# A change to a kernel

A Trainium2 kernel in Tile. Each change is traced through the code before it is run; then its result is given, and at the end why.

## The inputs

From the reference program:

~~~python
D_MODEL = 1024
BATCH = 1
SEQ = 2048
DEPTH = 1
CTX_LEN = 256
GRID_W = 64
N_HEADS = 8
HEAD_DIM = 64
D_ATT = N_HEADS * HEAD_DIM
WIN_ROWS_MAX = 8
WIN_COLS = 16
D_CONV = 512
CONV_WIDTH = 31
N_GROUPS = 4
EXPERTS_PER_GROUP = 8
N_EXPERTS = N_GROUPS * EXPERTS_PER_GROUP
TOP_K_IN_GROUP = 2
D_EXPERT = 512
MOE_BLOCK = 128
NORM_EPS = 1e-6
NEG_INF = -1e30
Q0 = 0
K0 = Q0 + D_ATT
V0 = K0 + D_ATT
GLU0 = V0 + D_ATT
GA0 = GLU0 + 2 * D_CONV
GB0 = GA0 + D_MODEL
D_IN = GB0 + D_MODEL
kernel_name = "hybrid_natten_conformer_hmoe_dit"
_drawn_inputs = setup_inputs
def setup_inputs(seed: int = 0) -> dict:
    key = jax.random.key(seed)
    ks = jax.random.split(key, 25)
    L, D = DEPTH, D_MODEL
    def nrm(k, shape, s):
        return jax.random.normal(k, shape, jnp.float32) * s
    return {
        "x": nrm(ks[0], (BATCH, SEQ, D), 1.0),
        "c": nrm(ks[1], (BATCH, D), 1.0),
        "ctx": nrm(ks[2], (BATCH, CTX_LEN, D), 1.0),
        "c_ctx": nrm(ks[3], (D,), 1.0),
        "w_mod": nrm(ks[4], (L, D, 6 * D), 0.5 * D ** -0.5),
        "b_mod": nrm(ks[5], (L, 6 * D), 0.01),
        "norm_mix": 1.0 + nrm(ks[6], (L, D), 0.02),
        "w_in": nrm(ks[7], (L, D, D_IN), D ** -0.5),
        "rpb": nrm(ks[8], (L, N_HEADS, 2 * WIN_ROWS_MAX - 1, 2 * WIN_COLS - 1), 0.1),
        "w_att_out": nrm(ks[9], (L, D_ATT, D), D_ATT ** -0.5),
        "conv_w": nrm(ks[10], (L, CONV_WIDTH, D_CONV), CONV_WIDTH ** -0.5),
        "conv_b": nrm(ks[11], (L, D_CONV), 0.01),
        "conv_ln_g": 1.0 + nrm(ks[12], (L, D_CONV), 0.02),
        "conv_ln_b": nrm(ks[13], (L, D_CONV), 0.01),
        "w_conv_out": nrm(ks[14], (L, D_CONV, D), D_CONV ** -0.5),
        "w_o": nrm(ks[15], (L, D, D), D ** -0.5),
        "norm_ffn": 1.0 + nrm(ks[16], (L, D), 0.02),
        "w_router_group": nrm(ks[17], (L, D, N_GROUPS), D ** -0.5),
        "b_router_group": nrm(ks[18], (L, N_GROUPS), 0.01),
        "w_router_expert": nrm(ks[19], (L, D, N_EXPERTS), D ** -0.5),
        "b_router_expert": nrm(ks[20], (L, N_EXPERTS), 0.01),
        "w_exp_gate": nrm(ks[21], (L, N_EXPERTS, D, D_EXPERT), D ** -0.5),
        "w_exp_up": nrm(ks[22], (L, N_EXPERTS, D, D_EXPERT), D ** -0.5),
        "w_exp_down": nrm(ks[23], (L, N_EXPERTS, D_EXPERT, D), D_EXPERT ** -0.5),
        "final_norm": 1.0 + nrm(ks[24], (D,), 0.02),
    }
def setup_inputs(seed=0):
    import zlib
    import numpy as np
    out = dict(_drawn_inputs(seed))
    spreads = {}
    factors = {'ctx': 3.399,
     'b_mod': 5.087,
     'norm_mix': 8.0,
     'rpb': 8.0,
     'conv_b': 8.0,
     'conv_ln_g': 8.0,
     'conv_ln_b': 8.0,
     'norm_ffn': 4.938,
     'b_router_group': 8.0,
     'b_router_expert': 8.0,
     'final_norm': 2.852}
    for name, (base, spread) in spreads.items():
        noise = np.random.default_rng([zlib.crc32(name.encode()), seed]).standard_normal(out[name].shape)
        drawn = base * np.exp(spread * noise) if base else spread * noise
        out[name] = __import__('jax').numpy.asarray(drawn.astype(out[name].dtype))
    for name, factor in factors.items():
        out[name] = (out[name] * factor).astype(out[name].dtype)
    return out
~~~

## The kernel

This version passes the check below. Parts that the changes do not touch are left out, as marked.

~~~python
from contextlib import ExitStack
import concourse.bass as bass
import concourse.tile as tile
from concourse import mybir
F32 = mybir.dt.float32
F32R = mybir.dt.float32r
BF16 = mybir.dt.bfloat16
I32 = mybir.dt.int32
AF = mybir.ActivationFunctionType
OP = mybir.AluOpType
AX = mybir.AxisListType
PSUM = bass.MemoryType.PSUM
DRAM = bass.MemoryType.DRAM
S, D, CTX = 2048, 1024, 256
H, HD = 8, 64
NE, DE = 32, 512
NCH, CW = 4, 512
CT, NT = 256, 2
SK = S + CTX
TAPS = 31
EPS = 1e-6
BIG = 1e30
def _f(ap):
    return ap.bitcast(F32)
class Net:
    def __init__(self, ctx, tc, I, out, scratch):
        self.ctx, self.tc, self.nc = ctx, tc, tc.nc
        self.I, self.out, self.scratch = I, out, scratch
        nc = tc.nc
        self.V, self.A, self.P, self.T, self.SY = nc.vector, nc.scalar, nc.gpsimd, nc.tensor, nc.sync
    def split(self, hi, lo, src):
        self.A.activation(out=hi, in_=src, func=AF.Copy)
        self.V.tensor_tensor(out=lo, in0=src, in1=_f(hi), op=OP.subtract)
    def rstd(self, pool, ss, n, scale):
        V = self.V
        a = pool.tile([128, n], F32, name="rs_a")
        V.tensor_scalar(out=a, in0=ss, scalar1=scale, scalar2=EPS, op0=OP.mult, op1=OP.add)
        r = pool.tile([128, n], F32, name="rs_r")
        self.A.activation(out=r, in_=a, func=AF.Sqrt)
        y = pool.tile([128, n], F32, name="rs_y")
        V.reciprocal(out=y, in_=r)
        V.tensor_tensor(out=r, in0=y, in1=y, op=OP.mult)
        V.tensor_tensor(out=r, in0=r, in1=a, op=OP.mult)
        V.tensor_scalar(out=r, in0=r, scalar1=-0.5, scalar2=1.5, op0=OP.mult, op1=OP.add)
        V.tensor_tensor(out=y, in0=y, in1=r, op=OP.mult)
        return y
    def constants(self):
        ctx, tc, V, P, SY, I = self.ctx, self.tc, self.V, self.P, self.SY, self.I
        cp = self.cp = ctx.enter_context(tc.tile_pool(name="const", bufs=1))
        diff = cp.tile([128, 128], F32, name="diff")
        P.iota(diff, pattern=[[1, 128]], base=0, channel_multiplier=-1, allow_small_or_imprecise_dtypes=True)
        self.ident = cp.tile([128, 128], F32, name="ident")
        V.tensor_scalar(out=self.ident, in0=diff, scalar1=0.0, scalar2=None, op0=OP.is_equal)
        self.tri = cp.tile([128, 128], BF16, name="tri")
        V.tensor_scalar(out=self.tri, in0=diff, scalar1=0.0, scalar2=None, op0=OP.is_gt)
        self.ones = cp.tile([128, 128], BF16, name="ones")
        V.memset(self.ones, 1.0)
        self.mod = cp.tile([128, 48], F32, name="mod")
        self.modc = cp.tile([128, 16], F32, name="modc")
        self.small = {}
        for n, w in (("norm_mix", 8), ("norm_ffn", 8), ("conv_b", 4), ("conv_ln_g", 4), ("conv_ln_b", 4),
                     ("b_mod", 48)):
            t = cp.tile([128, w], F32, name=n)
            self.nc.scalar.dma_start(out=t, in_=I[n])
            self.small[n] = t
        t = cp.tile([128, 4, TAPS], F32, name="conv_w")
        self.nc.scalar.dma_start(out=t, in_=I["conv_w"])
        self.small["conv_w"] = t
    def mod_tiles(self, pool, jkp, js, scb, with_ctx):
        V, A, P, SY, I = self.V, self.A, self.P, self.SY, self.I
        for j in js:
            w = pool.tile([128, D], F32, name="wmod", bufs=4)
            SY.dma_start(out=w, in_=I["w_mod_t"][j])
            scr = jkp.tile([128, D], F32, name="junk")
            V.scalar_tensor_tensor(out=scr, in0=w, scalar=1.0, in1=scb[:, 0, :], op0=OP.mult, op1=OP.mult,
                                   accum_out=self.mod[:, j:j + 1])
            if with_ctx:
                pr = pool.tile([128, D], F32, name="mprod", bufs=2)
                P.tensor_tensor(out=pr, in0=w, in1=scb[:, 1, :], op=OP.mult)
                A.activation(out=pr, in_=pr, func=AF.Copy, accum_out=self.modc[:, j:j + 1])
    def stage_a(self):
        ctx, tc, nc = self.ctx, self.tc, self.nc
        V, A, P, T, SY, I = self.V, self.A, self.P, self.T, self.SY, self.I
# ... lines 84 to 91 left out
        tpp = st.enter_context(tc.tile_pool(name="tp", bufs=2, space=PSUM))
        pjp = st.enter_context(tc.tile_pool(name="pj", bufs=4, space=PSUM))
        jkp = s3.enter_context(tc.tile_pool(name="jk", bufs=1, space=PSUM))
        xp = s3.enter_context(tc.tile_pool(name="x", bufs=2, side="right"))
        mod, modc, small, ident = self.mod, self.modc, self.small, self.ident
        with tc.tile_pool(name="mod", bufs=1) as mp:
            scb = mp.tile([128, 2, D], F32, name="scb")
            SY.dma_start(out=scb, in_=bass.AP(tensor=I["cc"].tensor, offset=I["cc"].offset,
                                              ap=[[0, 128], [D, 2], [1, D]]))
            A.activation(out=scb, in_=scb, func=AF.Silu)
            self.mod_tiles(mp, jkp, list(range(8, 16)) + list(range(8)), scb, True)
        hp = st.enter_context(tc.tile_pool(name="h", bufs=1))
        hTh, hTl = [], []
        for c in range(NCH):
            hTh.append(hp.tile([128, 8, CW], F32R, name=f"hTh{c}"))
            hTl.append(hp.tile([128, 8, CW], F32R, name=f"hTl{c}"))
        wp = st.enter_context(tc.tile_pool(name="w", bufs=2))
        s2 = ExitStack()
        op = s2.enter_context(tc.tile_pool(name="o", bufs=2))
        cxp = s3.enter_context(tc.tile_pool(name="hc", bufs=1, side="right"))
        hTh.append(cxp.tile([128, 8, CTX], F32R, name="hTh4"))
        hTl.append(cxp.tile([128, 8, CTX], F32R, name="hTl4"))
        AB = {}
        def ab(key, m):
            bm = small["b_mod"]
            a = self.cp.tile([128, 8], F32, name="a1" + key)
            b = self.cp.tile([128, 8], F32, name="b1" + key)
            V.tensor_tensor(out=a, in0=m[:, 8:16], in1=bm[:, 8:16], op=OP.add)
            V.scalar_tensor_tensor(out=a, in0=a, scalar=1.0, in1=small["norm_mix"], op0=OP.add, op1=OP.mult)
            V.tensor_tensor(out=b, in0=m[:, 0:8], in1=bm[:, 0:8], op=OP.add)
            AB[key] = a, b
        def load_chunk(c):
            src, nt, key = (I["x"], 4, "x") if c < NCH else (I["ctx"], 2, "c")
            base = c * 4 if c < NCH else 0
            ss = xp.tile([128, 4], F32, name="ss")
            xs = []
            for t in range(nt):
                x = xp.tile([128, D], F32, name="xt", bufs=4)
                nc.scalar.dma_start(out=x, in_=src[(base + t) * 128:(base + t + 1) * 128, :])
                j = jkp.tile([128, D], F32, name="junk")
                A.activation(out=j, in_=x, func=AF.Square, accum_out=ss[:, t:t + 1])
                xs.append(x)
            return xs, ss, nt, key
        def norm_chunk(c, loaded):
            xs, ss, nt, key = loaded
            a1, b1 = AB[key]
            r = self.rstd(xp, ss[:, :nt], nt, 1.0 / D)
            for t in range(nt):
                V.tensor_scalar(out=xs[t], in0=xs[t], scalar1=r[:, t:t + 1], scalar2=None, op0=OP.mult)
            w = nt * 128
            for k in range(8):
                p = tpp.tile([128, CW], F32, name="tp")
                for t in range(nt):
                    T.transpose(p[:, t * 128:(t + 1) * 128], xs[t][:, k * 128:(k + 1) * 128], ident)
                f = xp.tile([128, CW], F32, name="hf")
                A.activation(out=f[:, :w], in_=p[:, :w], func=AF.Identity, scale=a1[:, k:k + 1], bias=b1[:, k:k + 1])
                V.tensor_copy(out=hTh[c][:, k, :], in_=f[:, :w])
                V.tensor_tensor(out=hTl[c][:, k, :], in0=f[:, :w], in1=_f(hTh[c][:, k, :]), op=OP.subtract)
        def load_w(m):
            f = wp.tile([128, 8, 128], F32, name="wf")
            SY.dma_start(out=f, in_=I["w_in"][m])
            h = wp.tile([128, 8, 128], F32R, name="wh")
            l = wp.tile([128, 8, 128], F32R, name="wl")
            self.split(h, l, f)
            return h, l
        def project(w, c):
            n = CW if c < NCH else CTX
            p = pjp.tile([128, CW], F32, name="pj")
            for k in range(8):
                T.matmul(p[:, :n], w[0][:, k, :], hTh[c][:, k, :], start=(k == 0), stop=False)
                T.matmul(p[:, :n], w[0][:, k, :], hTl[c][:, k, :], start=False, stop=False)
                T.matmul(p[:, :n], w[1][:, k, :], hTh[c][:, k, :], start=False, stop=(k == 7))
            return p[:, :n], n
        def do_qk(dst, i, w, c, scale):
            p, n = project(w, c)
            h = op.tile([128, CW], F32R, name="oh")
            l = op.tile([128, CW], F32R, name="ol")
            if scale == 1.0:
                self.split(h[:, :n], l[:, :n], p)
            else:
                A.activation(out=h[:, :n], in_=p, func=AF.Copy, scale=scale)
                V.scalar_tensor_tensor(out=l[:, :n], in0=p, scalar=scale, in1=_f(h[:, :n]), op0=OP.mult, op1=OP.subtract)
            SY.dma_start(out=dst[0, i, :, c * CW:c * CW + n], in_=_f(h[:, :n]))
            SY.dma_start(out=dst[1, i, :, c * CW:c * CW + n], in_=_f(l[:, :n]))
        def do_v(i, w, c):
            p, n = project(w, c)
            nt = n // 128
            f = xp.tile([128, CW], F32, name="hf")
            A.activation(out=f[:, :n], in_=p, func=AF.Copy)
            q = tpp.tile([128, CW], F32, name="tp")
            for t in range(nt):
                T.transpose(q[:, t * 128:(t + 1) * 128], f[:, t * 128:(t + 1) * 128], ident)
            o = xp.tile([128, 4, 2, 128], F32R, name="vs")
# ... lines 185 to 189 left out
        def pop(n):
            for _ in range(n):
                if filler:
                    filler.pop(0)()
        def conv_block(i, u):
            acc = up.tile([128, S], F32, name="cacc")
            cw = small["conv_w"]
            def tap(t):
                if t == 0:
                    V.tensor_scalar(out=acc, in0=u[:, 0:S], scalar1=cw[:, i, 0:1], scalar2=small["conv_b"][:, i:i + 1],
                                    op0=OP.mult, op1=OP.add)
                else:
                    V.scalar_tensor_tensor(out=acc, in0=u[:, t:t + S], scalar=cw[:, i, t:t + 1], in1=acc,
                                           op0=OP.mult, op1=OP.add)
                if t == TAPS - 1:
                    SY.dma_start(out=self.y_s[i], in_=acc)
            for t in range(TAPS):
                filler.append(lambda t=t: tap(t))
        def do_glu(i, u, wa, wg, c):
            pa, n = project(wa, c)
            pg, _ = project(wg, c)
            g = up.tile([128, CW], F32, name="sg")
            A.activation(out=g, in_=pg, func=AF.Sigmoid)
            V.tensor_tensor(out=u[:, 15 + c * CW:15 + (c + 1) * CW], in0=pa, in1=g, op=OP.mult)
        def do_gate(dst, i, w, c):
            p, n = project(w, c)
            g = up.tile([128, CW], F32, name="sg")
            A.activation(out=g, in_=p, func=AF.Sigmoid)
            SY.dma_start(out=dst[i, :, c * CW:(c + 1) * CW], in_=g)
# ... lines 219 to 238 left out
        up = st.enter_context(tc.tile_pool(name="u", bufs=2, side="right"))
        for i in range(4):
            u = up.tile([128, S + 30], F32, name="u")
# ... lines 242 to 265 left out
    def load_split(self, pool, stage, src, n, name):
        r = []
        for k in range(n):
            f = stage.tile([128, D], F32, name="wstage", bufs=2)
            self.SY.dma_start(out=f, in_=src[:, k, :])
            h = pool.tile([128, D], F32R, name=f"{name}h{k}", bufs=1)
            l = pool.tile([128, D], F32R, name=f"{name}l{k}", bufs=1)
            self.split(h, l, f)
            r.append((h, l))
        return r
    def stage_conv(self):
        ctx, tc, nc = self.ctx, self.tc, self.nc
        V, A, P, T, SY, I = self.V, self.A, self.P, self.T, self.SY, self.I
        self.ycg_s = self.scratch("ycg_s", [8, 128, S], F32)
        ident, small = self.ident, self.small
        with ExitStack() as st:
            wp = st.enter_context(tc.tile_pool(name="cw", bufs=1))
            p = st.enter_context(tc.tile_pool(name="cv", bufs=2))
            sp = st.enter_context(tc.tile_pool(name="csp", bufs=4, space=PSUM))
            tp = st.enter_context(tc.tile_pool(name="ctp", bufs=2, space=PSUM))
            pp = st.enter_context(tc.tile_pool(name="cpp", bufs=2, space=PSUM))
            w = self.load_split(wp, p, I["w_conv"], 4, "wc")
            Z = {}
            def prepare(c):
                y = p.tile([128, 4, CW], F32, name="yt")
                SY.dma_start(out=y, in_=self.y_s[:, :, c * CW:(c + 1) * CW].rearrange("i p n -> p i n"))
                mv = p.tile([128, 4, 2], F32, name="mv")
                ps = []
                for t in range(4):
                    q = sp.tile([128, CW], F32, name="cs")
                    for i in range(4):
                        T.transpose(q[:, i * 128:(i + 1) * 128], y[:, i, t * 128:(t + 1) * 128], ident)
                    b = p.tile([128, 6], F32, name="bn")
# ... lines 299 to 303 left out
                for t in range(4):
                    x = p.tile([128, CW], F32, name="cx", bufs=6)
# ... lines 306 to 308 left out
                zh = p.tile([128, 4, CW], F32R, name="zh")
                zl = p.tile([128, 4, CW], F32R, name="zl")
                for i in range(4):
                    q = tp.tile([128, CW], F32, name="ct")
                    for t in range(4):
                        T.transpose(q[:, t * 128:(t + 1) * 128], xs[t][:, i * 128:(i + 1) * 128], ident)
                    z = p.tile([128, CW], F32, name="z")
# ... lines 316 to 321 left out
            for c in range(NCH):
# ... lines 323 to 325 left out
                for m in range(8):
                    g = p.tile([128, CW], F32, name="cg", bufs=4)
                    nc.scalar.dma_start(out=g, in_=self.gb_s[m, :, c * CW:(c + 1) * CW])
                    q = pp.tile([128, CW], F32, name="co")
# ... lines 330 to 336 left out
    def bias_source(self):
        V, SY, I = self.V, self.SY, self.I
        pd = self.scratch("pd", [H, 15, 128], F32)
        with self.tc.tile_pool(name="bs", bufs=1, side="right") as p:
            r = p.tile([120, 31], F32, name="rp")
            SY.dma_start(out=r, in_=I["rpb"])
            t = p.tile([120, 128], F32, name="rpad")
# ... lines 344 to 351 left out
    def stage_attention(self, ap):
        ctx, tc, nc = self.ctx, self.tc, self.nc
        V, A, P, T, SY, I = self.V, self.A, self.P, self.T, self.SY, self.I
        ident = self.ident
        att = self.att = ap.tile([128, 4, S], F32, name="att")
        with ExitStack() as st:
            hp = st.enter_context(tc.tile_pool(name="ah", bufs=2))
            kp = st.enter_context(tc.tile_pool(name="ak", bufs=1))
            wp = st.enter_context(tc.tile_pool(name="aw", bufs=2))
            sp = st.enter_context(tc.tile_pool(name="as", bufs=2, space=PSUM))
            tp = st.enter_context(tc.tile_pool(name="at", bufs=2, space=PSUM))
            op = st.enter_context(tc.tile_pool(name="ao", bufs=2, space=PSUM))
            ck = kp.tile([128, 64], F32, name="ck")
            P.iota(ck, pattern=[[1, 64]], base=0, channel_multiplier=0, allow_small_or_imprecise_dtypes=True)
            cs = kp.tile([128, 1], F32, name="cs")
# ... lines 367 to 370 left out
            cm = kp.tile([128, 64], F32, name="cm")
            c2 = kp.tile([128, 64], F32, name="c2")
# ... lines 373 to 376 left out
            rm = kp.tile([128, 9], F32, name="rm")
# ... lines 378 to 380 left out
            NP, NPT = 3, 2
            Ps = [kp.tile([128, 7, 128], F32, name=f"P{i}") for i in range(NP)]
            for t in Ps:
                V.memset(t, 0.0)
            PTs = [(kp.tile([128, 8, 256], F32R, name=f"PTh{i}"), kp.tile([128, 8, 256], F32R, name=f"PTl{i}"))
# ... lines 386 to 390 left out
            HS = {}
            def load_head(h):
                b, r = h // 2, (h % 2) * 64
                q = hp.tile([128, S], F32R, name="q")
                kk = hp.tile([128, SK], F32R, name="kk")
                kl = hp.tile([64, SK], F32R, name="kl")
                v = hp.tile([128, SK // 128, 128], F32R, name="v")
# ... lines 398 to 403 left out
                E = hp.tile([128, 14, 64], F32, name="E")
# ... lines 405 to 410 left out
                W = hp.tile([128, 9, 64], F32, name="W")
# ... lines 412 to 415 left out
            def qk(n):
                h, j = divmod(n, 16)
                if j == 0:
                    if h == 0:
                        load_head(0)
                    den[h] = wp.tile([128, 16, 2], F32, name="den", bufs=3)
# ... lines 422 to 425 left out
                s = sp.tile([128, 2, 512], F32, name="s")
# ... lines 427 to 434 left out
                mc = wp.tile([128, 2], F32, name="mc", bufs=4)
                V.tensor_reduce(out=mc[:, 0:1], in_=sf[:, 0:256], op=OP.min, axis=AX.X)
                sb = wp.tile([128, 576], F32, name="sb", bufs=2)
# ... lines 438 to 444 left out
            def trans(n):
# ... lines 446 to 454 left out
                for blocks, i in (([2, 3, 4, 5], b0), (second, i0)):
                    m = len(blocks)
                    t = tp.tile([128, 4, 128], F32, name="t")
# ... lines 458 to 460 left out
            def pv(g):
# ... lines 462 to 469 left out
                o = op.tile([128, 256], F32, name="o")
# ... lines 471 to 478 left out
                w = wp.tile([64, 256], F32, name="ot")
                A.activation(out=w, in_=o[64:128], func=AF.Copy)
                V.tensor_tensor(out=att[r:r + 64, h // 2, gg * 256:(gg + 1) * 256], in0=o[0:64], in1=w, op=OP.add)
            def normalise(b):
                rd = wp.tile([128, 16, 2], F32, name="rd")
# ... lines 484 to 487 left out
                for c in range(NCH):
                    t = tp.tile([128, 4, 128], F32, name="t")
                    rx = wp.tile([128, 4, 2, 64], F32, name="rx")
# ... lines 491 to 495 left out
            N = H * 16
# ... lines 497 to 508 left out
    def mod_rest(self):
        V, A, P, T, SY, I = self.V, self.A, self.P, self.T, self.SY, self.I
        nc, tc, mod, small = self.nc, self.tc, self.mod, self.small
        self.rows = self.scratch("rows", [4, D], F32)
        with ExitStack() as st:
            p = st.enter_context(tc.tile_pool(name="mr", bufs=1))
            scb = p.tile([128, D], F32, name="scb2")
            SY.dma_start(out=scb, in_=I["cc"][0:1, :].to_broadcast([128, D]))
            A.activation(out=scb, in_=scb, func=AF.Silu)
            scr = p.tile([128, D], F32, name="mscr")
            for j in range(16, 48):
                w = p.tile([128, D], F32, name="wmod", bufs=2)
# ... lines 521 to 524 left out
            v4 = p.tile([128, 4, 8], F32, name="v4")
# ... lines 526 to 531 left out
    def stage_out(self):
        ctx, tc, nc = self.ctx, self.tc, self.nc
        V, A, P, T, SY, I = self.V, self.A, self.P, self.T, self.SY, self.I
        sc, ident, att = self.scratch, self.ident, self.att
        self.acc_s = sc("acc_s", [S + 128, D], F32)
        self.h2_s = sc("h2_s", [S + 128, D], F32)
        self.tab_s = sc("tab_s", [S * NE, 2], F32)
        cp = self.cp
        base = self.base = cp.tile([128, NE], F32, name="base")
        V.memset(base, 0.0)
        with ExitStack() as st:
            wp = st.enter_context(tc.tile_pool(name="ow", bufs=1))
            with tc.tile_pool(name="ostage", bufs=2, side="right") as sp:
                wa = self.load_split(wp, sp, I["w_att"], 4, "wa")
                wo = self.load_split(wp, sp, I["w_o"], 8, "wo")
                wrf = sp.tile([128, 8, 36], F32, name="wrf", bufs=1)
                SY.dma_start(out=wrf, in_=I["w_r"])
                wr = wp.tile([128, 8, 72], F32R, name="wr")
                self.split(wr[:, :, 0:36], wr[:, :, 36:72], wrf)
            p = st.enter_context(tc.tile_pool(name="ot", bufs=2, side="right"))
            rp = st.enter_context(tc.tile_pool(name="rt", bufs=2, side="right"))
            tp = st.enter_context(tc.tile_pool(name="otp", bufs=2, space=PSUM))
            pp = st.enter_context(tc.tile_pool(name="opp", bufs=4, space=PSUM))
            lp = st.enter_context(tc.tile_pool(name="olp", bufs=1, space=PSUM))
            br = wp.tile([128, 36], F32, name="br")
            SY.dma_start(out=br, in_=I["b_r"].to_broadcast([128, 36]))
            rows = []
            for r in range(3):
                t = wp.tile([128, D], F32, name=f"row{r}")
# ... lines 561 to 563 left out
            it = wp.tile([128, NE, 2], F32, name="it")
# ... lines 565 to 568 left out
            z = p.tile([128, D], F32, name="xn", bufs=3)
# ... lines 570 to 572 left out
            d4 = wp.tile([128, 4], F32, name="d4")
            P.iota(d4, pattern=[[-1, 4]], base=4, channel_multiplier=0, allow_small_or_imprecise_dtypes=True)
            d32 = wp.tile([128, NE], F32, name="d32")
            P.iota(d32, pattern=[[-1, NE]], base=NE, channel_multiplier=0, allow_small_or_imprecise_dtypes=True)
            tok = wp.tile([128, 16], F32, name="tok")
# ... lines 578 to 581 left out
            def merge(c):
                cs = slice(c * CT, (c + 1) * CT)
                ah = p.tile([128, 4, CT], F32R, name="ah", bufs=1)
                al = p.tile([128, 4, CT], F32R, name="al", bufs=1)
                for b in range(4):
                    self.split(ah[:, b, :], al[:, b, :], att[:, b, cs])
                mh = p.tile([128, 8, CT], F32R, name="mh", bufs=1)
                ml = p.tile([128, 8, CT], F32R, name="ml", bufs=1)
                for m in range(8):
                    g = p.tile([128, CT], F32, name="ga", bufs=2)
                    y = p.tile([128, CT], F32, name="yc", bufs=2)
                    nc.scalar.dma_start(out=g, in_=self.ga_s[m, :, cs])
                    nc.scalar.dma_start(out=y, in_=self.ycg_s[m, :, cs])
                    q = pp.tile([128, CW], F32, name="pp")[:, :CT]
# ... lines 596 to 604 left out
            def tokens(c, t, mh, ml):
                r0 = (c * NT + t) * 128
                ts = slice(t * 128, (t + 1) * 128)
                x = p.tile([128, D], F32, name="xo", bufs=2)
                nc.scalar.dma_start(out=x, in_=I["x"][r0:r0 + 128, :])
                xm = p.tile([128, D], F32, name="xm", bufs=1)
                for half in range(2):
                    hs = slice(half * CW, (half + 1) * CW)
                    q = pp.tile([128, CW], F32, name="pp")
# ... lines 614 to 620 left out
                ss = rp.tile([128, 1], F32, name="ss")
                A.activation(out=xm, in_=x, func=AF.Square, accum_out=ss)
                r = self.rstd(rp, ss, 1, 1.0 / D)
                h = p.tile([128, D], F32, name="xn", bufs=3)
                V.scalar_tensor_tensor(out=h, in0=x, scalar=r, in1=a2r, op0=OP.mult, op1=OP.mult)
                P.tensor_tensor(out=h, in0=h, in1=b2r, op=OP.add)
                SY.dma_start(out=self.h2_s[r0:r0 + 128, :], in_=h)
                return h
            def logits(hs):
                lg = lp.tile([128, CT], F32, name="lg")
                for k in range(8):
                    q = tp.tile([128, CT], F32, name="tp")
                    for t in range(NT):
                        T.transpose(q[:, t * 128:(t + 1) * 128], hs[t][:, k * 128:(k + 1) * 128], ident)
                    hh = p.tile([128, CT], F32R, name="h2h")
                    hl = p.tile([128, CT], F32R, name="h2l")
                    self.split(hh, hl, q)
                    if k < 7:
                        T.matmul(lg[:72], wr[:, k, :], hh, start=(k == 0), stop=False)
                        T.matmul(lg[:36], wr[:, k, 0:36], hl, start=False, stop=False)
                    else:
                        T.matmul(lg[:36], wr[:, k, 0:36], hl, start=False, stop=False)
                        T.matmul(lg[:72], wr[:, k, :], hh, start=False, stop=True)
                f = p.tile([72, CT], F32, name="lgf", bufs=1)
                A.activation(out=f, in_=lg[:72], func=AF.Copy)
                q = tp.tile([128, CT], F32, name="tp")
                q4 = q[:, 0:72 * NT].rearrange("p (t e) -> p t e", t=NT)
                for t in range(NT):
                    T.transpose(q4[:, t, :], f[:, t * 128:(t + 1) * 128], ident[:72, :72])
                l = rp.tile([128, NT, 36], F32, name="l")
                V.tensor_tensor(out=l, in0=q4[:, :, 36:72], in1=M4(br, 36), op=OP.add)
                V.tensor_tensor(out=l, in0=q4[:, :, 0:36], in1=l, op=OP.add)
                return l
            def first_max(x, n, dn, nm):
                mx = rp.tile([128, NT], F32, name=nm + "m")
                V.tensor_reduce(out=mx, in_=x, op=OP.max, axis=AX.X)
                o = rp.tile([128, NT, n], F32, name=nm + "o")
                V.tensor_tensor(out=o, in0=x, in1=B4(mx, n), op=OP.is_equal)
                V.tensor_tensor(out=o, in0=o, in1=M4(dn, n), op=OP.mult)
                i = rp.tile([128, NT], F32, name=nm + "i")
                V.tensor_reduce(out=i, in_=o, op=OP.max, axis=AX.X)
                V.tensor_tensor(out=o, in0=M4(dn, n), in1=B4(i, n), op=OP.is_equal)
                return o, mx, i
            def route(c, l):
                gl, el = l[:, :, 0:4], l[:, :, 4:36]
                og, gm, _ = first_max(gl, 4, d4, "g")
                e4 = rp.tile([128, NT, 4], F32, name="e4")
                V.tensor_tensor(out=e4, in0=gl, in1=B4(gm, 4), op=OP.subtract)
                A.activation(out=e4, in_=e4, func=AF.Exp)
                w = rp.tile([128, NT, 2], F32, name="w")
                pg = rp.tile([128, NT], F32, name="pg")
                V.tensor_reduce(out=pg, in_=e4, op=OP.add, axis=AX.X)
                V.reciprocal(out=pg, in_=pg)
                V.tensor_scalar(out=og, in0=og, scalar1=BIG, scalar2=-BIG, op0=OP.mult, op1=OP.add)
                em = rp.tile([128, NT, NE], F32, name="em")
                V.tensor_tensor(out=em.rearrange("p t (g e) -> p t g e", g=4),
                                in0=el.rearrange("p t (g e) -> p t g e", g=4),
                                in1=og[:, :, :, None].to_broadcast([128, NT, 4, 8]), op=OP.add)
                o1, v1, i1 = first_max(em, NE, d32, "a")
                V.scalar_tensor_tensor(out=em, in0=o1, scalar=-3 * BIG, in1=em, op0=OP.mult, op1=OP.add)
                o2, v2, i2 = first_max(em, NE, d32, "b")
                ex = rp.tile([128, NT], F32, name="ex")
                V.tensor_tensor(out=ex, in0=v2, in1=v1, op=OP.subtract)
                A.activation(out=ex, in_=ex, func=AF.Exp)
                r = rp.tile([128, NT], F32, name="r")
                V.tensor_scalar(out=r, in0=ex, scalar1=1.0, scalar2=None, op0=OP.add)
                V.reciprocal(out=r, in_=r)
                src = rp.tile([128, NT, 2, 2], F32, name="src")
                V.tensor_copy(out=src[:, :, :, 0], in_=B4(tok[:, c * NT:(c + 1) * NT], 2))
                V.tensor_tensor(out=src[:, :, 0, 1], in0=r, in1=pg, op=OP.mult)
                V.tensor_tensor(out=src[:, :, 1, 1], in0=src[:, :, 0, 1], in1=ex, op=OP.mult)
                m = rp.tile([128, NT, NE], BF16, name="m")
                V.tensor_tensor(out=m, in0=o1, in1=o2, op=OP.add)
                q = tp.tile([128, CT], F32, name="tp")
                qp, qb = q[:, 0:NE * NT].rearrange("p (t e) -> p t e", t=NT), q[:, 128:128 + NE]
                for t in range(NT):
                    for u in range(t):
                        T.matmul(qp[:, t, :], self.ones, m[:, u, :], start=(u == 0), stop=False)
                    T.matmul(qp[:, t, :], self.tri, m[:, t, :], start=(t == 0), stop=True)
                for t in range(NT):
                    T.matmul(qb, self.ones, m[:, t, :], start=(t == 0), stop=(t == NT - 1))
                pb = rp.tile([128, NT, NE], F32, name="pb")
                V.tensor_tensor(out=pb, in0=qp, in1=M4(base, NE), op=OP.add)
                V.tensor_tensor(out=base, in0=qb, in1=base, op=OP.add)
                ad = rp.tile([128, NT, 2], F32, name="ad")
                for k, (o, i) in enumerate(((o1, i1), (o2, i2))):
                    V.tensor_tensor(out=o, in0=o, in1=pb, op=OP.mult)
                    V.tensor_reduce(out=ad[:, :, k], in_=o, op=OP.add, axis=AX.X)
                    V.tensor_scalar(out=ad[:, :, k], in0=ad[:, :, k], scalar1=float(NE), scalar2=float(NE), op0=OP.mult,
                                    op1=OP.add)
                    V.tensor_tensor(out=ad[:, :, k], in0=ad[:, :, k], in1=i, op=OP.subtract)
                ix = rp.tile([128, NT, 2], I32, name="ix")
                V.tensor_copy(out=ix, in_=ad)
                for t in range(NT):
                    for k in range(2):
                        d = P.indirect_dma_start(
                            out=self.tab_s[:, :], out_offset=bass.IndirectOffsetOnAxis(ap=ix[:, t, k:k + 1], axis=0),
                            in_=src[:, t, k, :], in_offset=None)
                        for o in scat:
                            tc.declare_no_dep(d.ins, o.ins, reason="every assignment has its own slot")
                        scat.append(d)
            for c in range(S // CT):
                mh, ml = merge(c)
                hs = [tokens(c, t, mh, ml) for t in range(NT)]
                route(c, logits(hs))
    def stage_moe(self):
        ctx, tc, nc = self.ctx, self.tc, self.nc
        V, A, P, T, SY, I = self.V, self.A, self.P, self.T, self.SY, self.I
        ident = self.ident
        IO = bass.IndirectOffsetOnAxis
        with ExitStack() as st:
            cp = st.enter_context(tc.tile_pool(name="mc", bufs=1))
            wp = st.enter_context(tc.tile_pool(name="mw", bufs=1))
            sp = st.enter_context(tc.tile_pool(name="ms", bufs=1))
            p = st.enter_context(tc.tile_pool(name="mt", bufs=2))
            tp = st.enter_context(tc.tile_pool(name="mtp", bufs=2, space=PSUM))
            gp = st.enter_context(tc.tile_pool(name="mgp", bufs=2, space=PSUM))
            yp = st.enter_context(tc.tile_pool(name="myp", bufs=1, space=PSUM))
            cnt = cp.tile([1, NE], I32, name="cnt")
            V.tensor_copy(out=cnt, in_=self.base[0:1, :])
            V.tensor_scalar(out=cnt, in0=cnt, scalar1=127, scalar2=None, op0=OP.add)
            V.tensor_scalar(out=cnt, in0=cnt, scalar1=7, scalar2=None, op0=OP.arith_shift_right)
            g2r = cp.tile([128, D], F32, name="g2r")
            SY.dma_start(out=g2r, in_=self.rows[3:4, :].to_broadcast([128, D]))
            slot = cp.tile([128, 2, NE, 2], F32, name="slot")
            SY.dma_start(out=slot, in_=self.tab_s[0:2 * 128 * NE, :].rearrange("(b p e) c -> p b e c", b=2, p=128))
            ids = cp.tile([128, 2, NE], I32, name="ids")
            V.tensor_copy(out=ids, in_=slot[:, :, :, 0])
            _, nblk = nc.values_load_multi_w_load_instructions(
                cnt, min_val=0, max_val=S // 128,
                skip_runtime_bounds_check_because="an expert has at most one slot per token")
            pah = cp.tile([128, 4, 128], F32R, name="pah")
            pal = cp.tile([128, 4, 128], F32R, name="pal")
            pid = cp.tile([128, 1], I32, name="pid")
            pgw = cp.tile([128, 1], F32, name="pgw")
            WG, WD = {}, {}
            def load_expert(e):
                for d, src, n, tag, bufs in ((WG, I["w_gu"], 8, "g", 11), (WD, I["w_d"], 4, "d", 6)):
                    d[e] = []
                    for k in range(n):
                        f = sp.tile([128, D], F32, name="ws", bufs=5)
                        SY.dma_start(out=f, in_=src[e, k])
                        h = wp.tile([128, D], F32R, name="wh" + tag, bufs=bufs)
                        l = wp.tile([128, D], F32R, name="wl" + tag, bufs=bufs)
                        A.activation(out=h, in_=f, func=AF.Copy)
                        eng = P if (tag, k) in (("g", 3), ("d", 1)) else V
                        eng.tensor_tensor(out=l, in0=f, in1=_f(h), op=OP.subtract)
                        d[e].append((h, l))
            def gather(idx):
                x = p.tile([128, D], F32, name="xg")
                P.indirect_dma_start(out=x, out_offset=None, in_=self.h2_s[:, :], in_offset=IO(ap=idx, axis=0))
                return x
            def gate_up(e, x):
                xh = p.tile([128, 8, 128], F32R, name="xh")
                xl = p.tile([128, 8, 128], F32R, name="xl")
                for b in range(2):
                    t = tp.tile([128, 4, 128], F32, name="t")
                    for k in range(4):
                        T.transpose(t[:, k, :], x[:, (b * 4 + k) * 128:(b * 4 + k + 1) * 128], ident)
                    self.split(xh[:, b * 4:b * 4 + 4, :], xl[:, b * 4:b * 4 + 4, :], t)
                g = gp.tile([128, DE], F32, name="g")
                u = gp.tile([128, DE], F32, name="u")
                for k in range(8):
                    h, l = WG[e][k]
                    for o, c in ((g, slice(0, DE)), (u, slice(DE, 2 * DE))):
                        T.matmul(o, xh[:, k, :], h[:, c], start=(k == 0), stop=False)
                        T.matmul(o, xh[:, k, :], l[:, c], start=False, stop=False)
                        T.matmul(o, xl[:, k, :], h[:, c], start=False, stop=(k == 7))
                s = p.tile([128, DE], F32, name="s")
                A.activation(out=s, in_=g, func=AF.Silu)
                V.tensor_tensor(out=s, in0=s, in1=u, op=OP.mult)
                return s
            def down(e):
                y = p.tile([128, D], F32, name="y", bufs=1)
                qs = [yp.tile([128, CW], F32, name=f"y{half}") for half in range(2)]
                for k in range(4):
                    h, l = WD[e][k]
                    for half, q in enumerate(qs):
                        c = slice(half * CW, (half + 1) * CW)
                        T.matmul(q, pah[:, k, :], h[:, c], start=(k == 0), stop=False)
                        T.matmul(q, pah[:, k, :], l[:, c], start=False, stop=False)
                        T.matmul(q, pal[:, k, :], h[:, c], start=False, stop=(k == 3))
                for half, q in enumerate(qs):
                    c = slice(half * CW, (half + 1) * CW)
                    V.scalar_tensor_tensor(out=y[:, c], in0=q, scalar=pgw, in1=g2r[:, c], op0=OP.mult, op1=OP.mult)
                P.indirect_dma_start(out=self.acc_s[:, :], out_offset=IO(ap=pid[:, :1], axis=0), in_=y, in_offset=None,
                                     compute_op=OP.add)
            def pend(s, idx, w):
                t = tp.tile([128, 4, 128], F32, name="t")
                for k in range(4):
                    T.transpose(t[:, k, :], s[:, k * 128:(k + 1) * 128], ident)
                self.split(pah, pal, t)
                V.tensor_copy(out=pid, in_=idx)
                V.tensor_copy(out=pgw, in_=w)
            load_expert(0)
            for e in range(NE):
                x = gather(ids[:, 0, e:e + 1])
                s = gate_up(e, x)
                if e + 1 < NE:
                    load_expert(e + 1)
                if e:
                    down(e - 1)
                pend(s, ids[:, 0, e:e + 1], slot[:, 0, e, 1:2])
                with tc.If(nblk[e] > 1):
                    x = gather(ids[:, 1, e:e + 1])
                    s = gate_up(e, x)
                    down(e)
                    pend(s, ids[:, 1, e:e + 1], slot[:, 1, e, 1:2])
                    with tc.If(nblk[e] > 2):
                        with tc.For_i(2, nblk[e], 1) as b:
                            sl = p.tile([128, 2], F32, name="sl")
                            SY.dma_start(out=sl, in_=self.tab_s.rearrange("(p e) c -> p e c", e=NE)[bass.ds(b * 128, 128), e, :])
                            si = p.tile([128, 1], I32, name="si")
                            V.tensor_copy(out=si, in_=sl[:, 0:1])
                            x = gather(si[:, 0:1])
                            s = gate_up(e, x)
                            down(e)
                            pend(s, si, sl[:, 1:2])
            down(NE - 1)
    def stage_end(self):
        tc, nc = self.tc, self.nc
        V, A, SY, I = self.V, self.A, self.SY, self.I
        with tc.tile_pool(name="fin", bufs=4) as p:
            fn = p.tile([128, D], F32, name="fn", bufs=1)
            SY.dma_start(out=fn, in_=I["final_norm"].to_broadcast([128, D]))
            for t in range(S // 128):
                x = p.tile([128, D], F32, name="fx", bufs=6)
                (SY if t % 2 else nc.scalar).dma_start(out=x, in_=self.acc_s[t * 128:(t + 1) * 128, :])
                j = p.tile([128, D], F32, name="fj")
                ss = p.tile([128, 1], F32, name="fs")
                A.activation(out=j, in_=x, func=AF.Square, accum_out=ss)
                r = self.rstd(p, ss, 1, 1.0 / D)
                V.scalar_tensor_tensor(out=j, in0=x, scalar=r, in1=fn, op0=OP.mult, op1=OP.mult)
                SY.dma_start(out=self.out[t * 128:(t + 1) * 128, :], in_=j)
_INS = ["x", "ctx", "cc", "w_mod_t", "b_mod", "norm_mix", "w_in", "rpb", "w_att", "conv_w", "conv_b", "conv_ln_g",
        "conv_ln_b", "w_conv", "w_o", "norm_ffn", "w_r", "b_r", "w_gu", "w_d", "final_norm"]
def _layout(np, i):
    a = {k: np.asarray(v) for k, v in i.items()}
# ... lines 859 to 874 left out
    for n in ("conv_b", "conv_ln_g", "conv_ln_b"):
        o[n] = col(a[n][0], 4)
    o["w_r"] = kp(np.concatenate([a["w_router_group"][0], a["w_router_expert"][0]], axis=1), 8)
    o["b_r"] = np.concatenate([a["b_router_group"][0], a["b_router_expert"][0]])[None]
    gu = np.stack([a["w_exp_gate"][0], a["w_exp_up"][0]], axis=2)
    o["w_gu"] = gu.reshape(NE, 8, 128, 2 * DE)
    o["w_d"] = a["w_exp_down"][0].reshape(NE, 4, 128, D)
    o["final_norm"] = a["final_norm"].reshape(1, D)
    return o
def build(tc, I, out, scratch=None, stop=None):
    with ExitStack() as ctx:
        if scratch is None:
            dp = ctx.enter_context(tc.tile_pool(name="dram", bufs=1, space=DRAM))
            scratch = lambda n, s, d: dp.tile(s, d, name=n)
# ... lines 889 to 891 left out
        if stop == "a":
            return
        net.bias_source()
        net.stage_conv()
        if stop == "conv":
            return
        with tc.tile_pool(name="att", bufs=1, side="right") as ap:
            net.stage_attention(ap)
            if stop == "att":
                d = scratch("att_s", [128, 4, S], F32)
                tc.nc.sync.dma_start(out=d, in_=net.att)
                return
            net.mod_rest()
            net.stage_out()
        if stop == "out":
            d = scratch("base_s", [128, NE], F32)
            tc.nc.sync.dma_start(out=d, in_=net.base)
            return
        net.stage_moe()
        net.stage_end()
def kernel(**inputs):
# ... lines 913 to 915 left out
    laid = _layout(np, inputs)
    nc = bacc.Bacc("TRN2", target_bir_lowering=False, num_devices=1)
    arrays, I = {}, {}
    for n in _INS:
        v = np.ascontiguousarray(laid[n])
        arrays[f"in_{n}_dram"] = v
        I[n] = nc.dram_tensor(f"in_{n}_dram", v.shape, mybir.dt.from_np(v.dtype), kind="ExternalInput").ap()
    out = nc.dram_tensor("out_0_dram", (S, D), F32, kind="ExternalOutput").ap()
    with tile.TileContext(nc) as tc:
        build(tc, I, out)
    r = run_bass_kernel_spmd(nc, [arrays], core_ids=[0])
    return r.results[0]["out_0_dram"].reshape(1, S, D)
~~~

## The check

Each version is built for the chip and then run in the instruction-level simulator with its race detector on. The run must end, and the outputs must be finite and agree with the reference within bounds. A version can fail by a data race, a semaphore race, a deadlock, NaN or inf, wrong values, a read of memory that it has not written, or a refusal by the build. The simulator fills memory that was never written with NaN and refuses most reads of bytes that still belong to an earlier tile. Tile gives a tile its slot at its first write; tiles of one tag take their slots in the order in which the code first writes them, while other ready work may be reordered; a deadlock over slots is found when the kernel is built. The race detector takes semaphore waits and drains, with what follows from them, as order. Queue order serves between TensorE's matmuls and transposes, except in the row-tile case below; on another engine it does not order a compute instruction's write after an earlier compute instruction's read, whatever the distance. It also counts as data races, when nothing orders them, two engines on one PSUM bank and 32-partition quadrant, reads included; two matmuls from different row tiles of one tiling mode into one bank and quadrant; and two Pool instructions in which different Q7 cores both read or both write the same 16 partitions, the cores being counted from each operand's start partition. A wait on an engine's compute instruction covers its earlier compute instructions. Most reads of SBUF or PSUM bytes last written under another tensor's name are refused, padding included.

## Change 1, to the kernel above

~~~diff
--- before.py
+++ after.py
@@ -16,6 +16,7 @@
 NE, DE = 32, 512
 NCH, CW = 4, 512
 CT, NT = 256, 2
+GB, DB = 11, 6
 SK = S + CTX
 TAPS = 31
 EPS = 1e-6
@@ -751,26 +752,34 @@
                 skip_runtime_bounds_check_because="an expert has at most one slot per token")
             pah = cp.tile([128, 4, 128], F32R, name="pah")
             pal = cp.tile([128, 4, 128], F32R, name="pal")
+            ps = cp.tile([128, DE], F32, name="ps")
+            nid = cp.tile([128, 1], I32, name="nid")
+            ngw = cp.tile([128, 1], F32, name="ngw")
             pid = cp.tile([128, 1], I32, name="pid")
             pgw = cp.tile([128, 1], F32, name="pgw")
+            x1 = cp.tile([128, D], F32, name="x1")
+            V.memset(x1, 0.0)
             WG, WD = {}, {}
-            def load_expert(e):
-                for d, src, n, tag, bufs in ((WG, I["w_gu"], 8, "g", 11), (WD, I["w_d"], 4, "d", 6)):
-                    d[e] = []
-                    for k in range(n):
-                        f = sp.tile([128, D], F32, name="ws", bufs=5)
-                        SY.dma_start(out=f, in_=src[e, k])
-                        h = wp.tile([128, D], F32R, name="wh" + tag, bufs=bufs)
-                        l = wp.tile([128, D], F32R, name="wl" + tag, bufs=bufs)
-                        A.activation(out=h, in_=f, func=AF.Copy)
-                        eng = P if (tag, k) in (("g", 3), ("d", 1)) else V
-                        eng.tensor_tensor(out=l, in0=f, in1=_f(h), op=OP.subtract)
-                        d[e].append((h, l))
-            def gather(idx):
+            def load(d, e, ks):
+                src, tag, bufs = (I["w_gu"], "g", GB) if d is WG else (I["w_d"], "d", DB)
+                for k in ks:
+                    f = sp.tile([128, D], F32, name="ws", bufs=5)
+                    SY.dma_start(out=f, in_=src[e, k])
+                    h = wp.tile([128, D], F32R, name="wh" + tag, bufs=bufs)
+                    l = wp.tile([128, D], F32R, name="wl" + tag, bufs=bufs)
+                    A.activation(out=h, in_=f, func=AF.Copy)
+                    eng = P if (tag, k) in (("g", 4), ("d", 1)) else V
+                    eng.tensor_tensor(out=l, in0=f, in1=_f(h), op=OP.subtract)
+                    d.setdefault(e, []).append((h, l))
+            def gather(idx, x=None):
+                if x is not None:
+                    P.indirect_dma_start(out=x, out_offset=None, in_=self.h2_s[:, :], in_offset=IO(ap=idx, axis=0),
+                                         bounds_check=S - 1, oob_is_err=False)
+                    return x
                 x = p.tile([128, D], F32, name="xg")
                 P.indirect_dma_start(out=x, out_offset=None, in_=self.h2_s[:, :], in_offset=IO(ap=idx, axis=0))
                 return x
-            def gate_up(e, x):
+            def rows_t(x):
                 xh = p.tile([128, 8, 128], F32R, name="xh")
                 xl = p.tile([128, 8, 128], F32R, name="xl")
                 for b in range(2):
@@ -778,6 +787,16 @@
                     for k in range(4):
                         T.transpose(t[:, k, :], x[:, (b * 4 + k) * 128:(b * 4 + k + 1) * 128], ident)
                     self.split(xh[:, b * 4:b * 4 + 4, :], xl[:, b * 4:b * 4 + 4, :], t)
+                return xh, xl
+            def pend_t():
+                t = tp.tile([128, 4, 128], F32, name="t")
+                for k in range(4):
+                    T.transpose(t[:, k, :], ps[:, k * 128:(k + 1) * 128], ident)
+                self.split(pah, pal, t)
+                V.tensor_copy(out=pid, in_=nid)
+                V.tensor_copy(out=pgw, in_=ngw)
+            def gate_up(e, x, idx, w, mid=None):
+                xh, xl = x
                 g = gp.tile([128, DE], F32, name="g")
                 u = gp.tile([128, DE], F32, name="u")
                 for k in range(8):
@@ -786,10 +805,13 @@
                         T.matmul(o, xh[:, k, :], h[:, c], start=(k == 0), stop=False)
                         T.matmul(o, xh[:, k, :], l[:, c], start=False, stop=False)
                         T.matmul(o, xl[:, k, :], h[:, c], start=False, stop=(k == 7))
+                    if k == 1 and mid:
+                        mid()
                 s = p.tile([128, DE], F32, name="s")
                 A.activation(out=s, in_=g, func=AF.Silu)
-                V.tensor_tensor(out=s, in0=s, in1=u, op=OP.mult)
-                return s
+                V.tensor_tensor(out=ps, in0=s, in1=u, op=OP.mult)
+                V.tensor_copy(out=nid, in_=idx)
+                V.tensor_copy(out=ngw, in_=w)
             def down(e):
                 y = p.tile([128, D], F32, name="y", bufs=1)
                 qs = [yp.tile([128, CW], F32, name=f"y{half}") for half in range(2)]
@@ -805,37 +827,37 @@
                     V.scalar_tensor_tensor(out=y[:, c], in0=q, scalar=pgw, in1=g2r[:, c], op0=OP.mult, op1=OP.mult)
                 P.indirect_dma_start(out=self.acc_s[:, :], out_offset=IO(ap=pid[:, :1], axis=0), in_=y, in_offset=None,
                                      compute_op=OP.add)
-            def pend(s, idx, w):
-                t = tp.tile([128, 4, 128], F32, name="t")
-                for k in range(4):
-                    T.transpose(t[:, k, :], s[:, k * 128:(k + 1) * 128], ident)
-                self.split(pah, pal, t)
-                V.tensor_copy(out=pid, in_=idx)
-                V.tensor_copy(out=pgw, in_=w)
-            load_expert(0)
+            x = rows_t(gather(ids[:, 0, 0:1]))
+            load(WG, 0, range(GB - 8))
             for e in range(NE):
-                x = gather(ids[:, 0, e:e + 1])
-                s = gate_up(e, x)
+                load(WG, e, range(GB - 8, 8))
+                load(WD, e, range(0, DB - 4))
+                gather(ids[:, 1, e:e + 1], x1)
+                xn = gather(ids[:, 0, e + 1:e + 2]) if e + 1 < NE else None
+                gate_up(e, x, ids[:, 0, e:e + 1], slot[:, 0, e, 1:2], pend_t if e else None)
                 if e + 1 < NE:
-                    load_expert(e + 1)
+                    load(WG, e + 1, range(GB - 8))
                 if e:
                     down(e - 1)
-                pend(s, ids[:, 0, e:e + 1], slot[:, 0, e, 1:2])
+                load(WD, e, range(DB - 4, 4))
+                if e + 1 < NE:
+                    x = rows_t(xn)
                 with tc.If(nblk[e] > 1):
-                    x = gather(ids[:, 1, e:e + 1])
-                    s = gate_up(e, x)
+                    y = rows_t(x1)
+                    pend_t()
+                    gate_up(e, y, ids[:, 1, e:e + 1], slot[:, 1, e, 1:2])
                     down(e)
-                    pend(s, ids[:, 1, e:e + 1], slot[:, 1, e, 1:2])
                     with tc.If(nblk[e] > 2):
                         with tc.For_i(2, nblk[e], 1) as b:
                             sl = p.tile([128, 2], F32, name="sl")
                             SY.dma_start(out=sl, in_=self.tab_s.rearrange("(p e) c -> p e c", e=NE)[bass.ds(b * 128, 128), e, :])
                             si = p.tile([128, 1], I32, name="si")
                             V.tensor_copy(out=si, in_=sl[:, 0:1])
-                            x = gather(si[:, 0:1])
-                            s = gate_up(e, x)
+                            y = rows_t(gather(si[:, 0:1]))
+                            pend_t()
+                            gate_up(e, y, si, sl[:, 1:2])
                             down(e)
-                            pend(s, si, sl[:, 1:2])
+            pend_t()
             down(NE - 1)
     def stage_end(self):
         tc, nc = self.tc, self.nc
~~~

### Trace

1. Hunks in diff order.
 - Constants `GB, DB = 11, 6` are added.
 - Pool `mc` gains `ps` [128,512], `nid`, `ngw` and `x1` [128,1024], with `V.memset(x1, 0.0)`.
 - `load_expert(e)` becomes `load(d, e, ks)`, which appends to `WG[e]` or `WD[e]`. Tags `ws` (5), `whg`/`wlg` (11) and `whd`/`wld` (6) stay. The Pool share moves from k=3 to k=4 for "g".
 - `gather` may fill `x1`, with `bounds_check=S - 1, oob_is_err=False`.
 - `rows_t` is split out of `gate_up` (tags `xh`, `xl`, and PSUM `t`).
 - `pend_t` transposes `ps` into `pah`/`pal` and copies `nid`, `ngw` to `pid`, `pgw`.
 - `gate_up` takes ready rows, may call `mid` after k=1, and writes `ps`, `nid`, `ngw`.
 - The driver loop is reordered, and a final `pend_t()` precedes `down(NE - 1)`.

2. Space, since about 6 KiB is added. The unit is bytes per partition, small tiles rounded to 32.
 - `mc`: cnt 128, g2r 4096, slot 512, ids 256, pah and pal 4096, ps 2048, x1 4096, four scalars 128. Sum 15360.
 - `mw`: 11×2×4096 + 6×2×4096 = 139264. `ms`: 20480.
 - `mt`: xg 8192, xh 8192, xl 8192, s 4096, y 4096, sl and si 128. Sum 32896.
 - The printed `const` tiles with `base` and the four a1/b1 tiles: 2912.
 - Total 210912. The Trainium skill (SBUF size) gives 224 − 16 = about 208 KiB, which is 212992 bytes. About 2080 bytes remain. Rounding the small tiles to 128 instead adds about 1824 and still leaves roughly 256. It fits on the printed lines.

3. PSUM: `t` 2 banks, `g` and `u` 2 each, `y0` and `y1` 1 each, 8 in all, unchanged. Does the `mid` transpose clear the bits of the open groups `g` and `u`? It writes a `t` tile, which has its own bank, and the skill's PSUM page limits a `first_mm` clear to the bank written. The groups survive.

4. Slots of `whg`.
 - Prologue: WG[0] k 0..2, 3 tiles. Trip 0: k 3..7 makes 8, then WG[1] 0..2 makes 11.
 - Trip 1: WG[1] 3..7 needs five slots, those of WG[0] 0..4. Their last readers are `gate_up(0)` and the two inside `If(nblk[0] > 1)`, the second in the nested `For_i`, all earlier in the code. WG[2] 0..2 takes WG[0] 5..7.
 - A middle trip repeats this. Trip 31 loads k 3..7 only.
 - No tile waits for a reader that follows it.

5. Slots of `whd`.
 - Trip 0: WD[0] 0,1, then 2,3, making 4. Trip 1: WD[1] 0,1 makes 6. `down(0)` then reads WD[0], and `load(WD, e, range(DB - 4, 4))` comes after it, taking WD[0] 0,1.
 - Trip 2: WD[2] 0,1 takes WD[0] 2,3, released by the same `down(0)`.
 - In the conditional, `down(e)` needs all four tiles of WD[e]; the second load stands before the `If`. List orders are 0,1,2,3, as `down` indexes them.

6. `ws` has 5 slots. Each tile is freed by the ScalarE copy and the subtraction of its own k. These need only the `wh`/`wl` slots shown free in steps 4 and 5, so no cycle forms.

7. `xh`/`xl` have 2 slots. Before the `If`, `x = rows_t(xn)` holds slot A for trip e+1, read only by the next `gate_up`. Inside, `y = rows_t(x1)` takes slot B, and the `For_i` body asks for a third tile. Can it be given? B is last read by the conditional's `gate_up`, before the loop, and slots come from a free pool, so the loop tile takes B while A stays held. Under strict rotation it would wait for A, whose reader comes later, a deadlock. Allocation by free slot closes this, though it is the tightest spot. `xg` is lighter: `xn` is already read by `rows_t(xn)` before the `If`.

8. The pending pipeline, by values.
 - Trip 0: no `mid`; `gate_up` writes block (0,0) into `ps`, `nid`, `ngw`. There is no `down`.
 - If expert 0 has two blocks: `pend_t()` moves (0,0) to `pah`/`pid`/`pgw`, `gate_up` puts (0,1) in `ps`, and `down(0)` emits (0,0).
 - For a third block, `pend_t` moves (0,1), `gate_up` stores (0,2), and `down(0)` emits (0,1).
 - Trip 1: `mid` after k=1 moves the last block of expert 0, before `V.tensor_tensor(out=ps...)` overwrites it; `down(0)` emits it with WD[0].
 - End: `pend_t()` and `down(NE - 1)` emit the last. Each block is emitted once, with its own expert's weights.
 - Before the first `pend_t` every byte of `ps`, `nid` and `ngw` is written by `gate_up(0)`.

9. Are `pah` and `pid` rewritten while `down` still reads them? The new writers are traced tile writes, so the readers, the scatter DMA on `pid` included, are in the access history and produce waits. The same history covers `nid` and `ngw`, read and then written by VectorE.

10. `x1` gather. Slots of an expert's second block that no token fills carry a padding index; the `it` lines that set it are left out. The tables `h2_s` and `acc_s` have S+128 rows, which fits padding at S and above. With `bounds_check=S - 1` such rows are skipped and keep the old content: zeros from the memset, or a former expert's normalised row. All are finite, and the memset covers all 4096 bytes. The junk result goes to the padding index, which `nid` copies unchanged, so it does not reach rows below S. `stage_end` reads only `self.acc_s[t * 128:(t + 1) * 128, :]` for t up to 15, rows below 2048. Valid tokens have indices up to 2047 = S − 1, so none is dropped.

11. The gather into `x1` sits outside the `If`, while `rows_t(x1)` reads it inside. The next trip's gather follows that block in the code, a tracked write after read. The source `h2_s` is no longer written in this stage.

12. New operands. `ps` is fp32 SBUF, transposed by TensorE with `ident`. `V.tensor_tensor(out=ps, in0=s, in1=u)` has one PSUM input, as VectorE is allowed. The Pool subtraction at k=4 uses SBUF tiles only. `nid` stays int32 with values below 2^24, exact through VectorE. At e=31 `gather(ids[:, 0, e + 1...])` is guarded by `if e + 1 < NE`.

13. Weighing. The tightest places are the third `xh` tile in the loop (closed by free-pool slots), the 2 KiB of space left, and the skipped rows of `x1`. The riskiest new access is the bounded gather, closed by `V.memset(x1, 0.0)` together with the padding rows. No printed line leads to a failure, so the forecast is a pass; the residual risk lies in the build, over space or slots.

Verdict before the run: it passes the check (chance of passing: 80 in 100).

### Result

The version deadlocked.

~~~text
DeadlockException: Deadlock detected!
Tile whg_16100 (needed by I-16102, InstActivation from kernel.py::770) is waiting for a slot of tag 'whg' (without tag= or offset=, a tile's tag is its name) of pool 'mw' (bufs=11); all of that tag's slots are held by whg_15686, whg_15692, whg_15698, whg_15704, whg_15710, whg_15716, whg_15722, whg_15728, whg_15808, whg_15814, whg_15820.
Tile xh_15853 (needed by I-15852, BassTileConditionalBlock from kernel.py::845) is waiting for a slot of tag 'xh' (without tag= or offset=, a tile's tag is its name) of pool 'mt' (bufs=2); only 1 of that tag's slots is held (by xh_15836), but this control-flow block can't start until as many are free as its body uses.
Tile ws_16128 (needed by I-16129, InstDMACopy from kernel.py::767) is waiting for a slot of tag 'ws' (without tag= or offset=, a tile's tag is its name) of pool 'ms' (bufs=5); all of that tag's slots are held by ws_16098, ws_16104, ws_16110, ws_16116, ws_16122.
If the tiles on a line above must be live at the same time, raise bufs= for their tag or give some of them another tag.
  line 946, in kernel: with tile.TileContext(nc) as tc:
~~~

## Trying a fix

The `xh` line is the root: `xh_15836` holds one of 2 slots, and the block at 845 cannot start until its body's slots are free. That body creates two `xh` tiles, from `rows_t(x1)` and from the nested `For_i`. The added `x = rows_t(xn)` before the `If` holds the other slot until `gate_up(e + 1)`. Step 7 assumed tile-by-tile reuse; the block asks at its start. `gate_up(e + 1)` needs k=3..7 of its weights: `whg_16100` finds 8+3=11 slots held, and the eight old ones are read inside the block. The five `ws` tiles queue behind it. With these tags and the body as it is, a repair must leave two `xh` and two `xl` slots free at block entry. Third slots cost 8192 bytes against about 2080 left, so `rows_t(xn)` moves after the `If`; its gather stays early.

~~~diff
--- before.py
+++ after.py
@@ -841,6 +841,4 @@
                     down(e - 1)
                 load(WD, e, range(DB - 4, 4))
-                if e + 1 < NE:
-                    x = rows_t(xn)
                 with tc.If(nblk[e] > 1):
                     y = rows_t(x1)
@@ -858,4 +856,6 @@
                             gate_up(e, y, si, sl[:, 1:2])
                             down(e)
+                if e + 1 < NE:
+                    x = rows_t(xn)
             pend_t()
             down(NE - 1)
~~~

At block entry the last `xh` and `xl` reader is `gate_up(e)`, so both slots can come free, and the block then releases the `whg` slots. The new hold is `xn`, one of two `xg` slots across the block; its body creates one `xg` tile, since the second block uses `x1`. Space is unchanged. The deadlock may have hidden a fault in the bounded gather or in accesses carried across the `If`, but neither shows on printed lines. Chance of passing: 84 in 100.

The patched version passed the check.

The run confirms that moving `rows_t(xn)` behind the `If` removes the deadlock, with space and the bounded gather intact in the check; the patched version was not run on a chip. It cures the fault. It gives up preparing the next expert's rows ahead of the block, while their gather stays early. The cause says this call holds "the other slot", but it is the one held slot, `xh_15836`; the other was free.

## Why change 1 failed

Tile schedules an `If` with everything in it as one discrete unit, and the message adds that the block "can't start until as many are free as its body uses". A slot that frees in the middle of the body therefore does not help at its entry.

In the original kernel `gate_up` allocated and consumed its own `xh` and `xl`, so no such tile was live across the `If`.

On a chip. The build stops while the instructions are being ordered, so no program exists and nothing reaches a chip.

The trace in hindsight. Step 7 went wrong. It found the exact spot, A held across the `If` and two more tiles inside, then closed it with "Allocation by free slot closes this". That treats the loop's tile as if it could take B in the middle of the block. Two allocations in the body, two buffers and one tile carried across already called for the question of what the block needs at entry.

Steps 4 and 6 list true positions, but their conclusions assumed the block could start. "No tile waits for a reader that follows it" leaves out that the `If` itself waited, through `xh`, for the next trip's `gate_up`. Step 6's "no cycle forms" falls with it.

The sums of step 2 recount correctly to 210912 bytes. Step 13 ranked the right place first and then passed it on step 7's reason, so its "closed by free-pool slots" and "No printed line leads to a failure" are false too. The patched version carries `xn` across the block, in a tag of which the body takes one slot.

To carry over. When a change allocates a tile before a Tile `If` and reads it after, count per tag the slots held across the block plus those its whole body uses, nested loop included, against `bufs`. The body's share is at most `bufs`: this body creates more than two `t` tiles, which reuse two slots, and the patched version passes. Follow what the later reader needs back to tiles the block must still release.
